# A change to a kernel

A Trainium2 kernel in raw Bass. Each change is traced through the code before it is run; then its result is given, and at the end why.

## The inputs

From the reference program:

~~~python
D_MODEL = 1024
BATCH = 1
SEQ = 256
DEPTH = 1
EPS = 1e-6
GDN_HEADS = 4
GDN_DK = 128
GDN_DV = 128
CONV_K = 4
CHUNK = 64
SWA_HEADS = 8
SWA_DH = 64
DILATED_BRANCHES = ((128, 1), (512, 4), (2048, 16))
SWA_BLOCK = 128
REL_BUCKETS = 32
REL_MAX_DIST = 2048
N_EXPERTS = 32
TOP_K = 4
D_FF = D_MODEL
SWIGLU_LIMIT = 7.0
SWIGLU_ALPHA = 1.702
MOE_BLOCK = 256
IN_WIDTHS = (GDN_HEADS * GDN_DK, GDN_HEADS * GDN_DK, GDN_HEADS * GDN_DV, GDN_HEADS * GDN_DV,
             GDN_HEADS, GDN_HEADS, SWA_HEADS * SWA_DH, SWA_HEADS * SWA_DH, SWA_HEADS * SWA_DH)
IN_DIM = sum(IN_WIDTHS)
CONV_DIM = 2 * GDN_HEADS * GDN_DK + GDN_HEADS * GDN_DV
MIX_WIDTH = GDN_HEADS * GDN_DV + SWA_HEADS * SWA_DH
kernel_name = 'hymba_gdn_dilated_swa_moe'
_drawn_inputs = setup_inputs
def setup_inputs(seed: int = 0) -> dict:
    key = jax.random.key(seed)
    ks = jax.random.split(key, 18)
    f32 = jnp.float32
    L = DEPTH
    nrm = jax.random.normal
    dt = jnp.exp(jax.random.uniform(ks[5], (L, GDN_HEADS), f32, math.log(1e-3), math.log(1e-1)))
    return {
        'x': nrm(ks[0], (BATCH, SEQ, D_MODEL), f32),
        'norm1_w': 1.0 + 0.05 * nrm(ks[1], (L, D_MODEL), f32),
        'w_in': nrm(ks[2], (L, D_MODEL, IN_DIM), f32) * D_MODEL ** -0.5,
        'conv_w': nrm(ks[3], (L, CONV_K, CONV_DIM), f32) * CONV_K ** -0.5,
        'a_log': jnp.log(jax.random.uniform(ks[4], (L, GDN_HEADS), f32, 1.0, 16.0)),
        'dt_bias': dt + jnp.log(-jnp.expm1(-dt)),
        'gdn_norm_w': 1.0 + 0.05 * nrm(ks[6], (L, GDN_DV), f32),
        'q_norm_w': 1.0 + 0.05 * nrm(ks[7], (L, SWA_DH), f32),
        'k_norm_w': 1.0 + 0.05 * nrm(ks[8], (L, SWA_DH), f32),
        'rel_bias': 0.5 * nrm(ks[9], (REL_BUCKETS, SWA_HEADS), f32),
        'w_out': nrm(ks[10], (L, MIX_WIDTH, D_MODEL), f32) * MIX_WIDTH ** -0.5,
        'norm2_w': 1.0 + 0.05 * nrm(ks[11], (L, D_MODEL), f32),
        'w_router': nrm(ks[12], (L, D_MODEL, N_EXPERTS), f32) * D_MODEL ** -0.5,
        'b_router': 0.01 * nrm(ks[13], (L, N_EXPERTS), f32),
        'w_gate_up': nrm(ks[14], (L, N_EXPERTS, D_MODEL, 2 * D_FF), f32) * D_MODEL ** -0.5,
        'b_gate_up': 0.01 * nrm(ks[15], (L, N_EXPERTS, 2 * D_FF), f32),
        'w_down': nrm(ks[16], (L, N_EXPERTS, D_FF, D_MODEL), f32) * D_FF ** -0.5,
        'b_down': 0.01 * nrm(ks[17], (L, N_EXPERTS, D_MODEL), f32),
    }
def setup_inputs(seed=0):
    import zlib
    import numpy as np
    out = dict(_drawn_inputs(seed))
    spreads = {}
    factors = {'k_norm_w': 4.171, 'b_gate_up': 8.0, 'b_down': 8.0}
    for name, (base, spread) in spreads.items():
        noise = np.random.default_rng([zlib.crc32(name.encode()), seed]).standard_normal(out[name].shape)
        drawn = base * np.exp(spread * noise) if base else spread * noise
        out[name] = __import__('jax').numpy.asarray(drawn.astype(out[name].dtype))
    for name, factor in factors.items():
        out[name] = (out[name] * factor).astype(out[name].dtype)
    return out
~~~

## The kernel

This version passes the check below. Parts that the changes do not touch are left out, as marked.

~~~python
import math
from contextlib import ExitStack
import concourse.bass as bass
import numpy as np
from concourse import mybir
ALU = mybir.AluOpType
ACT = mybir.ActivationFunctionType
AX_X = mybir.AxisListType.X
F32 = mybir.dt.float32
I32 = mybir.dt.int32
U32 = mybir.dt.uint32
P = 128
# ... lines 13 to 74 left out
        self.eng, self.sem, self.n = eng, sem, 0
# ... lines 76 to 81 left out
def hybrid_layer(nc, x, norm1_w, w_in, conv_w, a_log, dt_bias, gdn_norm_w, q_norm_w, k_norm_w,
                 rel_bias, w_out, norm2_w, w_router, b_router, w_gate_up, b_gate_up, w_down,
                 b_down, dist_table, out):
    S, D = x.shape[1], x.shape[2]
# ... lines 86 to 90 left out
    MAXB = N_EXP + (S * TOP_K - N_EXP) // SLOTS + 1
    assert T == 2 and D == 1024 and w_in.shape[2] == C_SWA + 3 * HS * DH
    NB_MAX = MAXB - 1
    TW = S + P
    with ExitStack() as ctx:
        def sb(name, shape, dt=F32):
            return ctx.enter_context(nc.sbuf_tensor(name, shape, dt))
        def sem(name):
            return ctx.enter_context(nc.semaphore(name))
# ... lines 100 to 169 left out
        actT_last, SGT_last, yb_last = pad, xgT[:, 0:S], sg
# ... lines 171 to 182 left out
        top = [r3[:, 16 * t:16 * t + 8] for t in range(T)]
        lg = [r3[:, 32 + 40 * t:32 + 40 * t + N_EXP + 4] for t in range(T)]
        left = [r3[:, 112 + 40 * t:112 + 40 * t + N_EXP + 4] for t in range(T)]
        ex = [r3[:, 192 + 32 * t:224 + 32 * t] for t in range(T)]
        gone = [r3[:, 256 + 32 * t:288 + 32 * t] for t in range(T)]
        mask = [r3[:, 384 + 32 * t:416 + 32 * t] for t in range(T)]
        rm = [RM[:, t, 0:N_EXP] for t in range(T)]
        gates = [GB[:, t, 0:N_EXP] for t in range(T)]
        share = [r3[:, 320 + 32 * t:352 + 32 * t] for t in range(T)]
        gates4 = [r3[:, P * t:P * (t + 1)] for t in range(T)]
        oh, ohr, since = (tables[:, 64 * i:64 * i + MAXB] for i in range(3))
        gT = gates4
        rmT = r3[0:N_EXP, S:2 * S].rearrange("e (t n) -> e t n", t=T)
        more, end, beg, cnt, extra_at = (col[0:N_EXP, c:c + 1] for c in (24, 25, 26, 27, 28))
        minus_one = col[0:N_EXP, 3:4]
        within, beyond = (tables[:, 192 + P * i:192 + P * (i + 1)] for i in range(2))
        win_of, jump = r3[:, 448:480], r3[:, 480:512]
        at = [left[t][:, 0:N_EXP] for t in range(T)]
        pos4 = nrm[:, 7, 8:16]
        bank = [ctx.enter_context(nc.psum_tensor(f"bank{i}", [P, 512], F32)) for i in range(8)]
        swa_s = [bank[5], bank[6]]
        fd_dram = nc.dram_tensor("bias_by_distance", [HS, P, TW], F32, kind="Internal").ap()
        ld_x = [sem(f"ld_x{t}") for t in range(T)]
        ld_nrows, ld_w2p, ld_ba, ld_small, ld_rel = (
            sem(n) for n in ("ld_nrows", "ld_w2p", "ld_ba", "ld_small", "ld_rel"))
        ld_win = [sem(f"ld_win{i}") for i in range(4)]
        ld_first = sem("ld_first")
        ld_wout, ld_wr, ld_moe = sem("ld_wout"), sem("ld_wr"), sem("ld_moe")
        ld_tile = [sem(f"ld_tile{i}") for i in range(6)]
        ld_extra, ld_side = sem("ld_extra"), sem("ld_side")
        ld_end = [sem(f"ld_end{i}") for i in range(len(END_PIECES))]
        st_dist, ld_bias, st_out = sem("st_dist"), sem("ld_bias"), sem("st_out")
        consts, rel_one = sem("consts"), sem("rel_one")
        dve_step, act_step, pool_step = sem("dve_step"), sem("act_step"), sem("pool_step")
        w12_psum, w12_ready, wr_ready = sem("w12_psum"), sem("w12_ready"), sem("wr_ready")
        x_sq, diag_ready, xT_psum, xT_ready = sem("x_sq"), sem("diag_ready"), sem("xT_psum"), sem("xT_ready")
        row_psum, row_ready, xnT_ready = sem("row_psum"), sem("row_ready"), sem("xnT_ready")
        dist_psum, dist_ready, cw_ready = (sem(n) for n in ("dist_psum", "dist_ready", "cw_ready"))
        z_psum, z_evac, ba_psum = sem("z_psum"), sem("z_evac"), sem("ba_psum")
        ba_fold = sem("ba_fold")
        dec_dve, dec_act, g_ready, ug_ready = sem("dec_dve"), sem("dec_act"), sem("g_ready"), sem("ug_ready")
        gc_psum, gcrow_psum, gap_ready, e_ready = (
            sem(n) for n in ("gc_psum", "gcrow_psum", "gap_ready", "e_ready"))
        swa_sq, swa_ss, swa_root, swa_normed = sem("swa_sq"), sem("swa_ss"), sem("swa_root"), sem("swa_normed")
        qkT_psum = sem("qkT_psum")
        conv_ready, silu_ready, gsilu = sem("conv_ready"), sem("silu_ready"), sem("gsilu")
        l2_sq, l2_psum, l2_root, l2_done = sem("l2_sq"), sem("l2_psum"), sem("l2_root"), sem("l2_done")
        gdn_psum, gdn_dve, gdn_act = sem("gdn_psum"), sem("gdn_dve"), sem("gdn_act")
        s_psum, s_max, p_exp, p_ready, pt_psum, pt_ready, o_psum, o_ready = (
            sem(n) for n in ("s_psum", "s_max", "p_exp", "p_ready", "pt_psum", "pt_ready", "o_psum", "o_ready"))
        h_psum, h_ready, h_sq, h_rstd, hn_ready, hT_psum, hT_left, hT_right = (
            sem(n) for n in ("h_psum", "h_ready", "h_sq", "h_rstd", "hn_ready", "hT_psum", "hT_left", "hT_right"))
        lg_psum, lg_max, lg_exp, mask_ready, gates_ready, gT_psum, gT_ready = (
            sem(n) for n in ("lg_psum", "lg_max", "lg_exp", "mask_ready", "gates_ready", "gT_psum", "gT_ready"))
        cnt_psum, nb_ready, end_psum, rank_psum, rt_psum, rt_ready, tab_psum, tab_ready = (
            sem(n) for n in ("cnt_psum", "nb_ready", "end_psum", "rank_psum", "rt_psum", "rt_ready", "tab_psum",
                             "tab_ready"))
        w_used = sem("w_used")
        wgu_used, wdn_used = sem("wgu_used"), sem("wdn_used")
        g_min, sig_ready, act_ready, actT_psum, actT_ready = (
            sem(n) for n in ("g_min", "sig_ready", "act_ready", "actT_psum", "actT_ready"))
        nbl_psum, rmT_ready, gT_made = sem("nbl_psum"), sem("rmT_ready"), sem("gT_made")
        S_ready, SG_ready, oh_ready, SGT_psum, SGT_ready = (
            sem(n) for n in ("S_ready", "SG_ready", "oh_ready", "SGT_psum", "SGT_ready"))
        first_ready, gate_psum = sem("first_ready"), sem("gate_psum")
        xgT_psum, xgT_ready, y_ready, acc_done, out_ready = (
            sem(n) for n in ("xgT_psum", "xgT_ready", "y_ready", "acc_done", "out_ready"))
        counts_ready, off_psum, win_ready, pad_ready, chosen_ready, ch_psum, held, xs_ready = (
            sem(n) for n in ("counts_ready", "off_psum", "win_ready", "pad_ready", "chosen_ready", "ch_psum",
                             "held", "xs_ready"))
        up_step, out_left, out_right, st_right = (sem(n) for n in ("up_step", "out_left", "out_right", "st_right"))
        block = ctx.enter_context(nc.Block())
        win = w_in[0].rearrange("(k p) n -> p k n", p=P)
        PIECES = [512, 0, 1024, C_SWA, C_SWA + 512, C_SWA + 1024, C_GATE]
        CONV_AT = {1: 4, 2: 6, 3: 0, 4: 2, 5: 8, 6: 10}
        H_BANK, TURN_BANK, FIRST_BANK = [1, 0, 5, 6], [1, 0, 2, 3], [6, 2]
        L2_SQ = [sc[:, 0], sc[:, 1], a1m[:, 2], a1m[:, 3]]
        L2_BANK = [2, 3, 0, 1]
        def slot_at(slot, odd=0):
            if slot < 4:
                return slot * SLOT + odd * 4 * SLOT
            if slot < 8:
                return REST + (slot - 4) * SLOT + odd * 8 * SLOT
            return REST + (slot - 4) * SLOT
        def piece(j):
            at = slot_at(2 * (j % 4))
            return store[:, at:at + 2 * SLOT].rearrange("p (k n) -> p k n", n=512)
        def heads(ap, h=HG):
            return ap.rearrange("p (h n) -> p h n", h=h)
        def wide(cols, n):
            return cols.unsqueeze(2).to_broadcast([cols.shape[0], cols.shape[1], n])
        def each_head(mask):
            return mask.unsqueeze(1).to_broadcast([P, HG, P])
        def h_rows(t, k):
            return hn[:, t, k * P:(k + 1) * P]
        def expert_tile(e_ap, tile):
            if tile < 4:
                half, m = divmod(tile, 2)
                src = w_gate_up[0][e_ap, half * 4 * P:(half + 1) * 4 * P, :]
                return src.rearrange("a (p m i) n -> p m (a i n)", p=P, m=2)[:, m]
            half = tile - 4
            src = w_down[0][e_ap, half * 4 * P:(half + 1) * 4 * P, :]
            return src.rearrange("a (p c) n -> p (a c n)", p=P)
        def tile_dst(tile, odd=0):
            return store[:, bass.ds(slot_at(2 * tile, odd), 2 * SLOT)]
        def expert_half(e_ap, half):
            src = w_gate_up[0][e_ap, half * 4 * P:(half + 1) * 4 * P, :]
            return src.rearrange("a (p i) n -> p (a i n)", p=P)
        def half_dst(half, odd):
            return store[:, bass.ds(slot_at(4 * half, odd), 4 * SLOT)]
        side = tile_dst(3, 1)
        @block.sync
        def _(sp):
            sp.dma_start(hx[:, 0, :], x[0, 0:P, :]).then_inc(ld_x[0], 16)
            sp.dma_start(hx[:, 1, :], x[0, P:2 * P, :]).then_inc(ld_x[1], 16)
            c0 = PIECES[0]
            sp.dma_start(piece(0)[:, 0:4], win[:, 0:4, c0:c0 + 512]).then_inc(ld_first, 16)
            sp.dma_start(piece(0)[:, 4:], win[:, 4:, c0:c0 + 512]).then_inc(ld_win[0], 16)
            sp.wait_ge(consts, 1)
            sp.dma_start(wba[:, :, 0:2 * HG], win[:, :, C_BA:C_BA + 2 * HG]).then_inc(ld_ba, 16)
            sp.dma_start(dtab, dist_table).then_inc(ld_rel, 16)
            sp.dma_start(cw_rows, conv_w[0].rearrange("i (c p) -> (i c) p", p=P)).then_inc(ld_rel, 16)
            for j, c0 in enumerate(PIECES):
                if j == 0:
                    continue
                if j >= 4:
                    sp.wait_ge(z_psum, 2 * (j - 4) + 3)
                sp.dma_start(piece(j), win[:, :, c0:c0 + 512]).then_inc(ld_win[j % 4], 16)
                if j == 3:
                    sp.wait_ge(dist_ready, 1)
                    sp.dma_start(fd_dram, fdist.unsqueeze(1).to_broadcast([HS, P, TW])).then_inc(st_dist, 16)
                if j == 4:
                    sp.wait_ge(st_dist, 16)
                    sp.dma_start(bias[:], bass.AP(fd_dram.tensor, S - 1 - P, [[TW - 1, P], [P * TW, HS], [1, S]])
                                 ).then_inc(ld_bias, 16)
                    sp.dma_start(wout, w_out[0].rearrange("(k p) n -> p k n", p=P)).then_inc(ld_wout, 16)
            for i in (3, 0, 1, 2):
                sp.wait_ge(z_psum, 2 * (3 if i == 3 else 4 + i) + 3)
                sp.dma_start(tile_dst(i), expert_tile(slice(0, 1), i)).then_inc(ld_tile[i], 16)
            sp.wait_ge(ld_tile[2], 16)
            sp.dma_start(tile_dst(2, 1), expert_tile(slice(1, 2), 2)).then_inc(ld_tile[2], 16)
            sp.dma_start(extra[:, D:], expert_tile(slice(1, 2), 4)[:, D:]).then_inc(ld_extra, 16)
            sp.wait_ge(s_psum, 6)
            sp.dma_start(wr, w_router[0].rearrange("(k p) e -> p k e", p=P)).then_inc(ld_wr, 16)
            sp.dma_start(w2p[:].rearrange("p (h i) -> p h i", i=4),
                         norm2_w.rearrange("a (h p i) -> (a p) h i", p=P, i=4)).then_inc(ld_w2p, 16)
            sp.wait_ge(s_max, 6)
            sp.dma_start(side[:, 0:SLOT], expert_tile(slice(1, 2), 3)[:, 0:SLOT]).then_inc(ld_side, 16)
            sp.wait_ge(o_psum, 6)
            sp.wait_ge(gdn_dve, DVE_DONE[1, 12])
            sp.dma_start(tile_dst(1, 1), expert_tile(slice(1, 2), 1)).then_inc(ld_tile[1], 16)
            for c in range(4):
                sp.dma_start(bgu[N_EXP * c:N_EXP * (c + 1), :], b_gate_up[0][:, c * 512:(c + 1) * 512]
                             ).then_inc(ld_moe, 16)
            for c in range(2):
                rows = slice(2 * N_EXP + N_EXP * c, 3 * N_EXP + N_EXP * c)
                sp.dma_start(bdn[rows, :], b_down[0][:, c * 512:(c + 1) * 512]).then_inc(ld_moe, 16)
            sp.wait_ge(pt_psum, 6)
            sp.wait_ge(gdn_dve, DVE_DONE[1, "N"])
            sp.dma_start(side[:, SLOT:], expert_tile(slice(1, 2), 3)[:, SLOT:]).then_inc(ld_tile[3], 16)
            sp.wait_ge(gdn_psum, PE_DONE[1, 13])
            sp.dma_start(tile_dst(0, 1), expert_tile(slice(1, 2), 0)).then_inc(ld_tile[0], 16)
            sp.dma_start(extra[:, 0:D], expert_tile(slice(1, 2), 4)[:, 0:D]).then_inc(ld_extra, 16)
            sp.wait_ge(w_used, 1)
            sp.dma_start(tile_dst(5), expert_tile(slice(0, 1), 5)).then_inc(ld_tile[5], 16)
            sp.wait_ge(h_psum, 2 * T)
            sp.dma_start(tile_dst(4), expert_tile(slice(0, 1), 4)).then_inc(ld_tile[4], 16)
            def expert_of(b):
                return sp.value_load(nbl[0:1, bass.ds(b, 1)], min_val=0, max_val=N_EXP - 1)
            def load_down(m, e, off):
                for hf in range(2):
                    sp.wait_ge(wdn_used, 2 * m + (2 * off + hf - 1))
                    sp.dma_start(tile_dst(4 + hf), expert_tile(bass.ds(e, 1), 4 + hf)).then_inc(ld_tile[4 + hf], 16)
            def load_rows(m):
                for i in range(4):
                    sp.wait_ge(wgu_used, 4 * m + i - 3)
                    sp.wait_ge(ld_tile[i], 16 * m + 16)
                    sp.dma_start(tile_dst(i, (m + 1) % 2), expert_tile(slice(m + 1, m + 2), i)).then_inc(ld_tile[i], 16)
            def load_early():
                load_rows(1)
                sp.wait_ge(wdn_used, 1)
                sp.dma_start(tile_dst(4), expert_tile(slice(2, 3), 4)).then_inc(ld_tile[4], 16)
                sp.wait_ge(wdn_used, 2)
                sp.dma_start(tile_dst(5), expert_tile(slice(1, 2), 5)).then_inc(ld_tile[5], 16)
                load_rows(2)
                sp.wait_ge(wdn_used, 3)
                sp.dma_start(extra[:], expert_tile(slice(2, 3), 5)).then_inc(ld_extra, 16)
                sp.wait_ge(wdn_used, 4)
                sp.dma_start(tile_dst(5), expert_tile(slice(3, 4), 5)).then_inc(ld_tile[5], 16)
                load_rows(3)
                sp.wait_ge(wdn_used, 5)
                sp.dma_start(tile_dst(4), expert_tile(slice(3, 4), 4)).then_inc(ld_tile[4], 16)
            def load_block(m, e, e_next, down_at, whole, off=0, tiled=None):
                odd = sp.value_load(parity[0:1, bass.ds(m + (off + 1), 1)], min_val=0, max_val=1)
                for half in range(2):
                    if half == down_at:
                        load_down(m, e, off)
                    if whole:
                        sp.wait_ge(wgu_used, 4 * m + (4 * off + 2 * half - 2))
                        sp.wait_ge(ld_tile[2 * half], 16 * m + (16 * off + 16))
                        sp.dma_start(half_dst(half, odd), expert_half(bass.ds(e_next, 1), half)
                                     ).then_inc(ld_tile[2 * half], 16)
                        continue
                    for i in (2 * half, 2 * half + 1):
                        sp.wait_ge(wgu_used, 4 * m + (4 * off + i - 3))
                        sp.wait_ge(ld_tile[i], 16 * tiled if tiled and i % 2 else 16 * m + (16 * off + 16))
                        sp.dma_start(tile_dst(i, odd), expert_tile(bass.ds(e_next, 1), i)).then_inc(ld_tile[i], 16)
                if down_at == 2:
                    load_down(m, e, off)
# ... lines 392 to 479 left out
        def _(act):
# ... lines 481 to 505 left out
            def evac(u):
                act.wait_ge(z_psum, {1: 1, 0: 2}.get(u, u + 1))
                src = bank[z_bank(u)]
                if u == 0:
                    z.mark(act.copy(baT, src[:, 0:S]))
                elif u <= 6:
                    act.wait_ge(consts, 10)
                    z.mark(act.copy(zpad[:, CONV_AT[u]:CONV_AT[u] + 2, 3:3 + S],
                                    src[:].rearrange("p (c s) -> p c s", c=2)))
                elif u <= 12:
                    z.mark(act.copy(zswa[:, u - 7], src[:]))
                else:
                    z.mark(act.copy(gate[:, u - 13], src[:]))
# ... lines 519 to 588 left out
            def h_left(t):
# ... lines 590 to 592 left out
                hl.mark(act.copy(hnT[:, 0:4], heads(bank[TURN_BANK[2 * t]][:])))
# ... lines 594 to 611 left out
            for kind, a, s in ORDER:
# ... lines 613 to 623 left out
                elif kind == "gdn":
# ... lines 625 to 632 left out
                    elif s in ACT_STAGES:
                        act.wait_ge(gdn_psum, PE_DONE[a, s])
                        dst = {3: "E", 4: "N", 5: "E", 7: "N", 8: "E", 9: "N"}[s]
                        gdn.mark(act.copy(m[dst], X[:]))
# ... lines 637 to 645 left out
                elif kind == "T":
                    act.wait_ge(pt_psum, a + 1)
                    if a >= 2:
                        act.wait_ge(o_psum, a - 1)
                    pr.mark(act.copy(pt[:, a % 2], bank[7][:]))
                elif kind == "R":
                    h_sums(a)
                    h_normed(a)
                elif kind == "G":
                    exps(a)
                    fetch_table(ACT.Sqrt)
            h_sums(1)
            h_normed(1)
            exps(1)
            fetch_table(ACT.Sigmoid)
            def gated(b):
                act.wait_ge(g_min, b + 1)
                act.activation(sg, gt, ACT.Sigmoid, scale=ALPHA).then_inc(sig_ready, 1)
            def evacuate(b):
                act.wait_ge(SGT_psum, b + 1)
                act.copy(SGT, bank[7][:, 0:S]).then_inc(SGT_ready, 1)
            def window(b):
                at8 = act.value_load(win_at[0:1, bass.ds(b, 1)], min_val=0, max_val=KT * S * TOP_K)
                act.wait_ge(wgu_used, 4 * b)
                act.copy(xgT.rearrange("p (i h s) -> p i h s", i=4, h=2),
                         flow[:, bass.ds(at8, KT * SLOTS)].rearrange("p (s h i) -> p i h s", h=2, i=4)
                         ).then_inc(xgT_ready, 1)
            def output(b, src, dst=yb):
                act.wait_ge(wdn_used, 2 * b + 2)
                act.copy(dst, src[:]).then_inc(y_ready, 1)
            def expert_block(b):
                gated(b)
                evacuate(b)
                window(b + 1)
                output(b, bank[7])
            gated(0)
            evacuate(0)
            output(0, bank[7])
            gated(1)
            evacuate(1)
            act.wait_ge(win_ready, 1)
            act.wait_ge(xs_ready, 4)
            window(2)
            output(1, bank[7])
            with act.Fori(1, FINE_BLOCKS // 2) as pair:
                for i in range(2):
                    gated(2 * pair + i)
                    evacuate(2 * pair + i)
                    act.wait_ge(xs_ready, 2 * pair + (2 * i + 2))
                    window(2 * pair + (i + 1))
                    output(2 * pair + i, bank[7])
            act.wait_ge(xs_ready, 16)
            act.wait_ge(pad_ready, 1)
            with act.Fori(FINE_BLOCKS, TABLE_BLOCK) as b:
                expert_block(b)
            act.wait_ge(gT_psum, 1)
            act.wait_ge(rt_psum, 1)
            for t in range(T):
                Tally(act, gT_ready).mark(act.copy(gT[t], bank[6][:, t * P:(t + 1) * P]))
            Tally(act, rmT_ready).mark(act.copy(rmT, bank[6][0:N_EXP, S:2 * S].rearrange("e (t n) -> e t n", t=T)))
            expert_block(TABLE_BLOCK)
            act.wait_ge(tab_ready, 10)
            two_less = act.value_load(nbl[0:1, MAXB + 1:MAXB + 2], min_val=N_EXP - 2, max_val=NB_MAX - 2)
            with act.Fori(TABLE_BLOCK + 1, two_less) as b:
                expert_block(b)
            gated(two_less)
            evacuate(two_less)
            window(two_less + 1)
            gated(two_less + 1)
            act.wait_ge(SGT_psum, two_less + 2)
            act.copy(SGT_last, bank[6][:, 0:S]).then_inc(SGT_ready, 1)
            output(two_less, bank[7])
            output(two_less + 1, bank[5], yb_last)
            for t in range(T):
                act.wait_ge(acc_done, 2 * t + 2)
                act.copy(hx[:, t, 512:D], bank[2 * t + 1][:]).then_inc(out_right, 1)
                act.wait_ge(out_right, t + 1)
                act.dma_start(out[0, t * P:(t + 1) * P, 512:D], hx[:, t, 512:D]).then_inc(st_right, 16)
        @block.vector
        def _(dve):
            st = Tally(dve, dve_step)
            Tally(dve, rel_one).mark(dve.memset(rel[REL_BUCKETS:REL_BUCKETS + 1, :], 1.0))
            dve.wait_ge(consts, 9)
            dg = Tally(dve, diag_ready)
            first_evac = Tally(dve, z_evac)
            def rstd_diag(t):
                dve.wait_ge(x_sq, t + 1)
                st.step(dve.reciprocal(nrm[:, 1, 2 + t:3 + t], nrm[:, 1, t:t + 1]))
                dg.mark(dve.tensor_scalar(diag[t], ident[:], nrm[:, 1, 2 + t:3 + t], None, ALU.mult))
            xt = Tally(dve, xT_ready)
            def turned_x(i):
                t, q = divmod(i, 2)
                dve.wait_ge(xT_psum, i + 1)
                xt.mark(dve.tensor_tensor(xT[:, 4 * q:4 * q + 4, t * P:(t + 1) * P], heads(bank[i][:]),
                                          wide(w12[:, 4 * q:4 * q + 4], P), ALU.mult))
            dve.wait_ge(w12_psum, 1)
            Tally(dve, w12_ready).step(dve.tensor_copy(w12[:], bank[4][:, 0:2 * KT]))
            turned_x(0)
            turned_x(1)
            rstd_diag(0)
            turned_x(2)
            turned_x(3)
            rstd_diag(1)
            dve.wait_ge(row_psum, 1)
            Tally(dve, row_ready).step(dve.tensor_copy(rstd_row, bank[7][:, 0:S]))
            dve.wait_ge(z_psum, 1)
            dve.wait_ge(consts, 10)
            first_evac.mark(dve.tensor_tensor(
                zpad[:, CONV_AT[1]:CONV_AT[1] + 2, 3:3 + S], bank[z_bank(1)][:].rearrange("p (c s) -> p c s", c=2),
                rstd_row.unsqueeze(1).to_broadcast([P, 2, S]), ALU.mult))
            dve.wait_ge(consts, 20)
            st.mark(dve.tensor_copy(rep4[:].rearrange("e (c f) -> e c f", c=4),
                                    ident[0:N_EXP, 0:N_EXP].unsqueeze(1).to_broadcast([N_EXP, 4, N_EXP])))
            dd = Tally(dve, dec_dve)
            Tally(dve, ba_fold).mark(dve.reduce_sum(
                fold, ident[:].rearrange("p (c f) -> p f c", c=4)[:, 0:2 * HG, :], AX_X))
            dve.wait_ge(dist_psum, 1)
            Tally(dve, dist_ready).mark(dve.tensor_copy(fdist, bank[4][0:HS, 0:TW]))
            cwr = Tally(dve, cw_ready)
            cwr.step(dve.tensor_copy(cw[:].rearrange("p i c -> p (i c)"), bank[4][:, TW:TW + CONV_K * 12]))
            dve.wait_ge(ba_psum, 1)
            dve.wait_ge(ld_small, 16 * 8)
            ba = bank[3][:, 0:T * 2 * HG].rearrange("p (t n) -> p t n", t=T)
            st.mark(dve.tensor_scalar(gd[:, 4], ba[:, :, 0:HG], -1.0, None, ALU.mult))
            dd.mark(dve.tensor_tensor(gd[:, 3], ba[:, :, HG:2 * HG],
                                      gd[:, 1, 0].unsqueeze(1).to_broadcast([P, T, HG]), ALU.add))
            dd.mark(dve.tensor_scalar(col[:, 17:18], col[:, 17:18], DH ** -0.5, None, ALU.mult))
            cr, l2 = Tally(dve, conv_ready), Tally(dve, l2_done)
            def convolve(u):
                dve.wait_ge(z_evac, evacuated(u))
                pair = (CONV_AT[u], CONV_AT[u] + 1)
                for c in pair:
                    st.mark(dve.tensor_scalar(conv[:, c, :], zpad[:, c, 0:S], cw[:, 0, c:c + 1], None, ALU.mult))
                for i in range(1, CONV_K):
                    for c in pair:
                        dve.wait_ge(dve_step, st.n - 1)
                        ins = dve.scalar_tensor_tensor(out=conv[:, c, :], in0=zpad[:, c, i:i + S],
                                                       scalar=cw[:, i, c:c + 1], in1=conv[:, c, :],
                                                       op0=ALU.mult, op1=ALU.add)
                        if c == pair[1] and i == CONV_K - 1:
                            cr.mark(ins)
                        else:
                            st.mark(ins)
            convolve(1)
            dve.wait_ge(dec_act, 2)
# ... lines 791 to 935 left out
                        st.step(dve.tensor_tensor(heads(m["I"]), heads(Y[:]), wide(gd[:, 10, t], P), ALU.mult))
# ... lines 937 to 944 left out
                            st.mark(dve.tensor_tensor(heads(m["I"]), heads(Y[:]), wide(gd[:, 8, t], P), ALU.mult))
# ... lines 946 to 1094 left out
                dve.tensor_tensor(sg, gt, sg, ALU.mult).then_inc(up_step, 1)
                dve.wait_ge(wgu_used, 4 * b + 4)
                dve.tensor_scalar(up, bank[5][:], LIMIT, -LIMIT, ALU.min, ALU.max).then_inc(up_step, 1)
                dve.wait_ge(up_step, 2 * b + 2)
                dve.scalar_tensor_tensor(out=gt.rearrange("q (c r) -> q r c", c=4),
                                         in0=up.rearrange("q (r c) -> q r c", c=4), scalar=1.0,
                                         in1=sg.rearrange("q (r c) -> q r c", c=4), op0=ALU.add,
                                         op1=ALU.mult).then_inc(act_ready, 1)
                if not last:
                    dve.tensor_copy(oh_cur, oh4[:, bass.ds(b + 1, 1)].to_broadcast([P, SLOTS])
                                    ).then_inc(oh_ready, 1)
                dve.wait_ge(actT_psum, b + 1)
                dve.tensor_copy(actT_last if last else actT, turned[:]).then_inc(actT_ready, 1)
                if chunk is not None:
                    sorted_rows(chunk)
            expert_block(0, beside=first_chunk)
            sorted_rows(0)
            for b in range(1, FINE_BLOCKS):
                expert_block(b, chunk={1: 1, 3: 2, 5: 3, 7: 4, 8: 5, 9: 6}.get(b))
            choose(7)
            sorted_rows(7)
            dve.wait_ge(held, 2)
            for half in range(2):
                xs.mark(dve.tensor_copy(sorted_half(6, half), heads(hold[half])))
            dve.wait_ge(xs_ready, 16)
            with dve.Fori(FINE_BLOCKS, TABLE_BLOCK) as b:
                expert_block(b)
            g4 = Tally(dve, gates_ready)
            for t in range(T):
                g4.mark(dve.tensor_copy(gates4[t].rearrange("p (c e) -> p c e", c=4),
                                        gates[t].unsqueeze(1).to_broadcast([P, 4, N_EXP])))
            nb = Tally(dve, nb_ready)
            st.step(dve.tensor_scalar(more, cnt, float(SLOTS), None, ALU.is_gt))
            for j in range(2, S // SLOTS):
                ins = dve.scalar_tensor_tensor(out=more, in0=cnt, scalar=float(j * SLOTS), in1=more,
                                               op0=ALU.is_gt, op1=ALU.add)
                (st.step if j < S // SLOTS - 1 else nb.mark)(ins)
            def later_tables():
                dve.wait_ge(end_psum, 1)
                tr = Tally(dve, tab_ready)
                st.mark(dve.tensor_scalar(extra_at, bank[6][0:N_EXP, 443:444], -float(SLOTS), None, ALU.add))
                st.step(dve.tensor_scalar(col[0:N_EXP, 25:27], bank[6][0:N_EXP, 440:442], float(N_EXP), None, ALU.add))
                st.step(dve.tensor_scalar(oh, iota_b[:], beg, None, ALU.is_ge))
                st.step(dve.scalar_tensor_tensor(out=oh, in0=iota_b[:], scalar=end, in1=oh, op0=ALU.is_lt,
                                                 op1=ALU.mult))
                st.step(dve.tensor_scalar(since, iota_b[:], beg, 1.0, ALU.subtract, ALU.add))
                tr.mark(dve.tensor_scalar(nbl[0:1, MAXB:MAXB + 1], bank[6][0:1, 442:443], float(N_EXP), None, ALU.add))
                rt = Tally(dve, rt_ready)
                st.step(dve.scalar_tensor_tensor(out=ohr, in0=since, scalar=-float(SLOTS), in1=oh, op0=ALU.mult,
                                                 op1=ALU.mult))
                rt.mark(dve.scalar_tensor_tensor(out=oh, in0=iota_b[:], scalar=col[0:N_EXP, 8:9], in1=oh,
                                                 op0=ALU.is_equal, op1=ALU.add))
                for less in (2, 3, 4, 5):
                    tr.mark(dve.tensor_scalar(nbl[0:1, MAXB + less - 1:MAXB + less], bank[6][0:1, 442:443], float(N_EXP - less),
                                              None, ALU.add))
                dve.wait_ge(nbl_psum, 1)
                tr.mark(dve.tensor_copy(nbl[0:1, 0:MAXB], bank[6][0:1, 320:320 + MAXB]))
                tr.mark(dve.tensor_scalar(win_at[0:1, N_EXP:MAXB], bank[6][0:1, 384 + N_EXP:384 + MAXB], float(KT), None,
                                          ALU.mult))
                dve.wait_ge(tab_psum, 1)
                more_b = slice(N_EXP, MAXB)
                tr.mark(dve.tensor_copy(RM[:, :, more_b], bank[6][:, 0:T * MAXB].rearrange(
                    "p (t b) -> p t b", t=T)[:, :, more_b]))
                tr.mark(dve.tensor_copy(oh4[:, more_b], bank[6][:, 256 + N_EXP:256 + MAXB]))
                tr.step(dve.tensor_copy(GB[:, :, more_b], bank[6][:, 128:128 + T * MAXB].rearrange(
                    "p (t b) -> p t b", t=T)[:, :, more_b]))
            expert_block(TABLE_BLOCK, beside=later_tables)
            two_less = dve.value_load(nbl[0:1, MAXB + 1:MAXB + 2], min_val=N_EXP - 2, max_val=NB_MAX - 2)
            with dve.Fori(TABLE_BLOCK + 1, two_less) as b:
                expert_block(b)
            expert_block(two_less, turned=bank[6])
            expert_block(two_less + 1, last=True)
            for t in range(T):
                dve.wait_ge(acc_done, 2 * t + 1)
                dve.tensor_copy(hx[:, t, 0:512], bank[2 * t][:]).then_inc(out_left, 1)
        @block.tensor
        def _(pe):
            mm, tp = pe.matmul, pe.transpose
            pe.wait_ge(consts, 2)
            for _ in range(4):
                mm(bank[7][:, 0:S], ones[:], ones[:].unsqueeze(1).to_broadcast([P, 2, P]), start=True, stop=True)
            xt = Tally(pe, xT_psum)
            pe.wait_ge(consts, 9)
            pe.wait_ge(ld_nrows, 32)
            Tally(pe, w12_psum).mark(tp(bank[4][:, 0:2 * KT], nrows[:], ident[0:2 * KT, 0:2 * KT]))
            for i in range(2 * T):
                t, q = divmod(i, 2)
                pe.wait_ge(ld_x[t], 16)
                for k in range(4):
                    ins = tp(bank[i][:, k * P:(k + 1) * P], hx[:, t, (4 * q + k) * P:(4 * q + k + 1) * P], ident[:])
                xt.mark(ins)
            pe.wait_ge(consts, 20)
            z = Tally(pe, z_psum)
            def ring_bank(user):
                i = RING.index(user)
                if i >= 3:
                    pe.wait_ge(z_evac, i - 2)
                return bank[z_bank(user)]
            def take_shared(step):
                for users, first in ((BANK4, None), (BANK7, ("z", "f2", None))):
                    if step not in users:
                        continue
                    i = users.index(step)
                    kind, a, s = (users[i - 1] if i else first) or ("", 0, None)
                    if kind == "z":
                        pe.wait_ge(z_evac, evacuated(a))
                    elif kind == "gdn":
                        pe.wait_ge(gdn_dve, DVE_DONE[a, s])
                    elif kind:
                        pe.wait_ge(pt_ready if kind == "T" else o_ready, a + 1)
            def unit(u, ks=range(KT), cs=(0, 1)):
                if ks[0] or cs[0]:
                    dst = bank[z_bank(u)]
                elif u in LATE_UNITS:
                    take_shared(("z", u, None))
                    dst = bank[z_bank(u)]
                else:
                    dst = ring_bank(u)
                if u == 0:
                    pe.wait_ge(ld_ba, 16)
                    pe.wait_ge(xnT_ready, 2)
                    for k in range(KT):
                        c = N_EXP * (k % 4)
                        ins = mm(dst[c:c + N_EXP, 0:S], wba[:, k, :], xnT[:, k, :], start=k < 4, stop=k >= 4)
                    z.mark(ins)
                    return
                j, half = divmod(u - 1, 2)
                pe.wait_ge(ld_win[j % 4], 16 * (j // 4 + 1))
                w = piece(j)
                if j >= 3:
                    for k in ks:
                        ins = mm(dst[:], xnT[:, k, half * P:(half + 1) * P], w[:, k, :],
                                 start=k == 0, stop=k == KT - 1)
                else:
                    for c in cs:
                        c0 = (2 * half + c) * P
                        for k in range(KT):
                            ins = mm(dst[:, c * S:(c + 1) * S], w[:, k, c0:c0 + P], xnT[:, k, :],
                                     start=k == 0, stop=k == KT - 1)
                if ks[-1] == KT - 1 and cs[-1] == 1:
                    z.mark(ins)
            def first_unit():
                dst, w = bank[z_bank(1)], piece(0)
# ... lines 1238 to 1543 left out
            def combine(final=False, ts=range(T)):
                turned, y = (SGT_last, yb_last) if final else (SGT, yb)
# ... lines 1546 to 1637 left out
            def down(b, half, last_at=None):
# ... lines 1639 to 1657 left out
                ins.then_inc(wdn_used, 1)
# ... lines 1659 to 1661 left out
                if isinstance(chunk, int) and chunk == 6:
                    chunk = 7
                    chunk_half(chunk, 0)
                    chunk_half(chunk, 1)
                down(b, 1)
                if chunk is not None:
                    pe.wait_ge(xs_ready, 14 if isinstance(chunk, int) and chunk == 7 else 2 * chunk + 2)
            def first_rest():
                add_residual(0, 1)
                turn_gates(0)
                chunk_half(0, 1)
                turn_act(0)
                add_residual(1, 0)
                pe.wait_ge(actT_ready, 1)
                pe.wait_ge(SGT_ready, 1)
                down(0, 0)
                down(0, 1)
                chunk_half(0, 0)
                pe.wait_ge(xs_ready, 1)
            def second_block():
                gate_up(1, 1)
                add_residual(1, 1)
                pe.wait_ge(y_ready, 1)
                combine()
                turn_act(1)
                chunk_half(1, 1)
                turn_gates(1)
                pe.wait_ge(actT_ready, 2)
                pe.wait_ge(SGT_ready, 2)
                down(1, 0)
                chunk_half(1, 0)
                down(1, 1)
                pe.wait_ge(xs_ready, 3)
            def expert_block(b, odd, chunk=None):
                gate_up(b, odd)
                pe.wait_ge(y_ready, b)
                combine()
                rest(b, chunk)
            def later_block(b, odd, tiled=None):
                gate_up(b, odd, whole=tiled is None, tiled=tiled)
                pe.wait_ge(y_ready, b)
                combine()
                rest(b)
            def table_block(b, odd):
                turn_tables()
                gate_up(b, odd, whole=True, beside={1: later_blocks, 3: block_rows, 5: block_tables})
                pe.wait_ge(y_ready, b)
                combine()
                for t in range(T):
                    add_mixture(t)
                rest(b)
            def last_two(b, odd):
                gate_up(b, odd, tiled=FINE_BLOCKS + 2)
                pe.wait_ge(y_ready, b)
                combine()
                turn_act(b, bank[6])
                turn_gates(b)
                gate_up(b + 1, 1 - odd, tiled=FINE_BLOCKS + 3)
                pe.wait_ge(actT_ready, b + 1)
                pe.wait_ge(SGT_ready, b + 1)
                down(b, 0)
                turn_gates(b + 1, bank[6])
                turn_act(b + 1)
                down(b, 1)
                pe.wait_ge(actT_ready, b + 2)
                down(b + 1, 0, last_at=slot_at(0, odd))
                pe.wait_ge(y_ready, b + 1)
                combine(ts=(0,))
                down(b + 1, 1, last_at=slot_at(0, odd))
                combine(ts=(1,))
                pe.wait_ge(SGT_ready, b + 2)
                pe.wait_ge(y_ready, b + 2)
                combine(final=True)
            gate_up(0, 0, beside={3: offsets})
            first_rest()
            second_block()
            expert_block(2, 0)
            expert_block(3, 1, 2)
            with pe.Fori(2, FINE_BLOCKS // 2 - 1) as pair:
                expert_block(2 * pair, 0)
                expert_block(2 * pair + 1, 1, pair + 1)
            expert_block(FINE_BLOCKS - 2, 0, 5)
            expert_block(FINE_BLOCKS - 1, 1, 6)
            with pe.Fori(FINE_BLOCKS // 2, TABLE_BLOCK // 2) as pair:
                later_block(2 * pair, 0)
                later_block(2 * pair + 1, 1)
            table_block(TABLE_BLOCK, 0)
            later_block(TABLE_BLOCK + 1, 1)
            pe.wait_ge(tab_ready, 10)
            two_less = pe.value_load(nbl[0:1, MAXB + 1:MAXB + 2], min_val=N_EXP - 2, max_val=NB_MAX - 2)
            three_less = pe.value_load(nbl[0:1, MAXB + 2:MAXB + 3], min_val=N_EXP - 3, max_val=NB_MAX - 3)
            four_less = pe.value_load(nbl[0:1, MAXB + 3:MAXB + 4], min_val=N_EXP - 4, max_val=NB_MAX - 4)
            with pe.Fori(TABLE_BLOCK // 2 + 1, three_less >> 1) as pair:
                later_block(2 * pair, 0)
                later_block(2 * pair + 1, 1)
            with pe.If((two_less + 1) & 1):
                later_block(four_less, 0)
                later_block(three_less, 1, tiled=FINE_BLOCKS + 1)
                last_two(two_less, 0)
            with pe.Else():
                later_block(three_less, 0, tiled=FINE_BLOCKS + 1)
                last_two(two_less, 1)
_INS = ["x", "norm1_w", "w_in", "conv_w", "a_log", "dt_bias", "gdn_norm_w", "q_norm_w", "k_norm_w", "rel_bias",
        "w_out", "norm2_w", "w_router", "b_router", "w_gate_up", "b_gate_up", "w_down", "b_down"]
def kernel(**inputs):
    import numpy as _np
    import concourse.bacc as _bacc
    from concourse import mybir as _mybir
    from concourse.bass_utils import run_bass_kernel_spmd as _run
    nc = _bacc.Bacc("TRN2", target_bir_lowering=False, num_devices=1, dynamic_dma_scratch_size=1024)
    arrays, args = {}, []
    for name in _INS + ["dist_table"]:
        a = distance_table(inputs["x"].shape[1]) if name == "dist_table" else inputs[name]
        a = _np.ascontiguousarray(a)
        arrays[f"in_{name}_dram"] = a
        args.append(nc.dram_tensor(f"in_{name}_dram", a.shape, _mybir.dt.from_np(a.dtype), kind="ExternalInput").ap())
    shape = inputs["x"].shape
    args.append(nc.dram_tensor("out_dram", shape, _mybir.dt.float32, kind="ExternalOutput").ap())
    hybrid_layer(nc, *args)
    r = _run(nc, [arrays], core_ids=[0])
    return r.results[0]["out_dram"]
~~~

## The check

Each version is built for the chip and then run in the instruction-level simulator with its race detector on. The run must end, and the outputs must be finite and agree with the reference within bounds. A version can fail by a data race, a semaphore race, a deadlock, NaN or inf, wrong values, a read of memory that it has not written, or a refusal by the build. The simulator fills memory that was never written with NaN and refuses most reads of bytes that still belong to an earlier tile.

## Change 1, to the kernel above

~~~diff
--- before.py
+++ after.py
@@ -251,6 +251,7 @@
             sem(n) for n in ("counts_ready", "off_psum", "win_ready", "pad_ready", "chosen_ready", "ch_psum",
                              "held", "xs_ready"))
         up_step, out_left, out_right, st_right = (sem(n) for n in ("up_step", "out_left", "out_right", "st_right"))
+        y_right = sem("y_right")
         block = ctx.enter_context(nc.Block())
         win = w_in[0].rearrange("(k p) n -> p k n", p=P)
         PIECES = [512, 0, 1024, C_SWA, C_SWA + 512, C_SWA + 1024, C_GATE]
@@ -715,7 +716,8 @@
             act.wait_ge(SGT_psum, two_less + 2)
             act.copy(SGT_last, bank[6][:, 0:S]).then_inc(SGT_ready, 1)
             output(two_less, bank[7])
-            output(two_less + 1, bank[5], yb_last)
+            act.wait_ge(wdn_used, 2 * (two_less + 1) + 2)
+            act.copy(yb_last[:, 0:S], bank[5][:, 0:S]).then_inc(y_ready, 1)
             for t in range(T):
                 act.wait_ge(acc_done, 2 * t + 2)
                 act.copy(hx[:, t, 512:D], bank[2 * t + 1][:]).then_inc(out_right, 1)
@@ -1164,6 +1166,8 @@
                 expert_block(b)
             expert_block(two_less, turned=bank[6])
             expert_block(two_less + 1, last=True)
+            dve.wait_ge(wdn_used, 2 * (two_less + 1) + 2)
+            dve.tensor_copy(yb_last[:, S:], bank[5][:, S:]).then_inc(y_right, 1)
             for t in range(T):
                 dve.wait_ge(acc_done, 2 * t + 1)
                 dve.tensor_copy(hx[:, t, 0:512], bank[2 * t][:]).then_inc(out_left, 1)
@@ -1731,6 +1735,7 @@
                 combine(ts=(1,))
                 pe.wait_ge(SGT_ready, b + 2)
                 pe.wait_ge(y_ready, b + 2)
+                pe.wait_ge(y_right, 1)
                 combine(final=True)
             gate_up(0, 0, beside={3: offsets})
             first_rest()
~~~

### Trace

1. Hunks in order.
 - Hunk 1: new semaphore `y_right`.
 - Hunk 2 (ACT): `output(two_less + 1, bank[5], yb_last)` becomes a wait on `wdn_used` and a copy of `bank[5][:, 0:S]` into `yb_last[:, 0:S]`, incrementing `y_ready`.
 - Hunk 3 (DVE): the same wait, then a copy of `bank[5][:, S:]` into `yb_last[:, S:]`, incrementing `y_right`.
 - Hunk 4 (PE): `pe.wait_ge(y_right, 1)` before `combine(final=True)`.

2. Semaphore `y_right`. It has one increment, by 1, from a DVE instruction that runs once, outside any `Fori`. It has one wait, for 1, on PE. The printed names total under the 256 on the core, of which some are reserved, and `END_PIECES` adds a handful. The increment sits on the copy itself, so it fires on completion. No other increment can meet the wait.

3. ACT's wait. `output(b, ...)` waited for `2 * b + 2`; with b = two_less + 1 that is `2 * (two_less + 1) + 2`, the same number. For two_less = 30 it is 64: blocks 0 to 31, two `down` halves each, one increment per half through `ins.then_inc(wdn_used, 1)`. The copy still increments `y_ready` once, so PE's `pe.wait_ge(y_ready, b + 2)` with b = two_less still counts 32. The count closes.

4. DVE's wait. `two_less` is loaded on DVE by `dve.value_load(...)` from the same `nbl` cell, so the target is 64 too. Could DVE block PE before `down(b + 1, 1)`? PE needs `actT_ready` at b + 2, and DVE gives it inside `expert_block(two_less + 1, last=True)`, before the new wait. PE's `acc_done` and `combine(final=True)` follow the new copy. The order is DVE `actT_ready`, PE `down`, DVE copy, PE final combine, DVE `hx` copies: no cycle.

5. Destination. `yb_last` is `sg`, 512 columns wide as the former full-bank copy shows, and S is 256, so the two copies write columns 0..255 and 256..511. Are older readers of `sg` finished? The multiply into `sg` is followed by the `up_step` wait and the `scalar_tensor_tensor` that reads `sg` and increments `act_ready`. The activation transpose, `actT_ready`, `down` and `wdn_used` follow that. Both writers wait on the last of these. PE reads only after both `y_ready` and `y_right`. The bytes of `sg` are complete and ordered.

6. Operands. Both copies read fp32 PSUM and write fp32 SBUF, legal for ACT and DVE. Offset 256 × 4 = 1024 bytes is aligned. The next ACT instruction waits for `acc_done` at 2t + 2, the next DVE one at 2t + 1; neither reads `sg`.

7. Source bank. Bank 5 is [P, 512] fp32, exactly 2 KiB per partition: one bank. ACT reads columns 0..255 on all 128 partitions and DVE reads columns 256..511 on all 128 partitions, so they share every bank and quadrant. Is there an order between them? Both wait on the same `wdn_used` value. Neither waits for `y_ready` or `y_right`, which only PE consumes here. ACT's previous work, `output(two_less, bank[7])`, waits for 2·two_less + 2 = 62, and PE cannot pass the preceding `combine` calls without that output's `y_ready`, so ACT is already free. DVE's previous work ends at `actT_ready`, before the last downs. Both engines are therefore parked on 64 and released by one PE increment.

8. Are disjoint columns enough? The Trainium skill's PSUM page says they are not: two different engines on one bank and quadrant collide, ScalarE reads against VectorE reads included, whether at the same bytes or disjoint columns of that bank. Nothing arbitrates; an error is raised and readers mostly get wrong data. The page asks for guarding by bank and quadrant, not address. No semaphore guards these two reads.

9. Contrast with the neighbouring code: the final output split uses `bank[2 * t]` on DVE and `bank[2 * t + 1]` on ACT, different banks, so that split does not meet the rule. The split in the change stays inside one bank.

10. Weighing. Counts, progress, SBUF ordering and operand legality close. The remaining fault is the unordered ACT and DVE reading of bank 5, released by the same increment on every run. The forecast is a PSUM bank conflict, reported as a data race. The residual doubt is whether the detector flags two reads at disjoint columns; without such a report, the values would be right.

Verdict before the run: it fails with a data race (chance of passing: 22 in 100).

### Result

The version failed with a data race.

~~~text
PsumBankConflict: PSUM bank conflict (core 0): Activation READ(bank5) and the earlier DVE READ(bank5) both use PSUM bank 5, partitions 0-31, and nothing orders them: the earlier instruction is DVE instruction #639 and engine Activation is only synchronized with DVE instructions through #638.
Prior Instruction I-2725 : DVE TensorCopy wait:S[wdn_used]>=R[DVE_tmp_2718] out=[dt.float32@flow_set+10496:[[11264, 128], [1, 256]]] in=[dt.float32@bank5_set+256:[[512, 128], [1, 256]]]  update:S[y_right]++1
Current Instruction I-1637 : ACT TensorCopy wait:S[wdn_used]>=R[Activation_tmp_1634] out=[dt.float32@flow_set+10240:[[11264, 128], [1, 256]]] in=[dt.float32@bank5_set:[[512, 128], [1, 256]]]  update:S[y_ready]++1
~~~

## Trying a fix

Steps 7 and 8 found it: DVE I-2725 (#639, `y_right`) and ACT I-1637 (`y_ready`) read bank 5, both in partitions 0-31, unordered. ACT is synchronized only through #638. Splitting the copies at partition 64 separates their quadrants and keeps both engines copying.

~~~diff
--- before.py
+++ after.py
@@ -718,5 +718,5 @@
             output(two_less, bank[7])
             act.wait_ge(wdn_used, 2 * (two_less + 1) + 2)
-            act.copy(yb_last[:, 0:S], bank[5][:, 0:S]).then_inc(y_ready, 1)
+            act.copy(yb_last[0:64, :], bank[5][0:64, :]).then_inc(y_ready, 1)
             for t in range(T):
                 act.wait_ge(acc_done, 2 * t + 2)
@@ -1168,5 +1168,5 @@
             expert_block(two_less + 1, last=True)
             dve.wait_ge(wdn_used, 2 * (two_less + 1) + 2)
-            dve.tensor_copy(yb_last[:, S:], bank[5][:, S:]).then_inc(y_right, 1)
+            dve.tensor_copy(yb_last[64:P, :], bank[5][64:P, :]).then_inc(y_right, 1)
             for t in range(T):
                 dve.wait_ge(acc_done, 2 * t + 1)
~~~

ACT reads quadrants 0 and 1 and DVE reads quadrants 2 and 3, so the engines share no bank and quadrant. Together they still fill 128 partitions by 512 columns, and PE still waits for `y_ready` and `y_right`; no count changes. The remaining risks are a detector that also compares whole banks, though its message names partitions 0-31, and a second conflict hidden behind the first. Passing is likely. Chance of passing: 90 in 100.

The patched version passed the check.

The run confirms that the conflict between the two engines is gone and the outputs agree; the patched version was not run on a chip. The patch cures the fault: ACT takes partitions 0 to 63 and DVE 64 to 127, in different quadrants, with no wait added. It gives up the split by columns but keeps both engines copying without an order between them. The printed lines show no other place to mend.

## Why change 1 failed

The rule is on bank and quadrant, not address: the Trainium skill's PSUM page measured ScalarE reads against VectorE reads, disjoint columns included, as raising `PSUM_COLLISION` and mostly returning wrong data when they overlap, while different quadrants of one bank ran clean. Before the change, `output(two_less + 1, bank[5], yb_last)` left the whole evacuation to ACT. This kernel on a chip: not run.

The trace in hindsight. The forecast was right. Steps 7 and 8 decided it, and they hold. In `last_two` the waits `pe.wait_ge(actT_ready, b + 2)` and `pe.wait_ge(y_ready, b + 1)` both stand before `down(b + 1, 1, ...)`, so the earlier work of DVE and ACT is done before the increment that releases the two copies, as step 7 says. Its figures 62 and 64 are those for two_less = 30, the value taken in step 3; the conflict does not depend on that value. The first result settles step 10's doubt: the detector does flag two reads at disjoint columns. The patched version shows that it accepts two unordered reads in different quadrants of one bank.

To carry over. When a PSUM evacuation is split between ScalarE and VectorE, check whether both halves lie in one bank and share a quadrant; if so, a wait must order the two engines, even for reads of disjoint columns, or the split must move to different quadrants or banks.
